# A change to a kernel

A Trainium2 kernel in raw Bass for eight cores. Each change is traced through the code before it is run; then its result is given, and at the end why.

## The inputs

From the reference program:

~~~python
D_MODEL = 1024
BATCH = 8
SEQ = 2048
DEPTH = 1
DEC_BATCH = 4
DEC_SEQ = 4096
PAST_LEN = 128
N_MEM = 256
A_HEADS = 8
A_KV_HEADS = 2
A_GROUP = A_HEADS // A_KV_HEADS
A_HEAD_DIM = 64
A_HALF_WIN = 128
B_GROUPS = ((128, 1), (512, 4), (2048, 16))
B_N_GROUPS = 3
B_HEADS_PER_GROUP = 4
B_HEAD_DIM = 128
M_HEADS = 4
M_HEAD_DIM = 128
N_BRANCH = 3
BRANCH_WIDTH = D_MODEL // 2
D_FF = 4 * D_MODEL
EPS = 1e-6
NEG_INF = -1e30
A_Q_W = A_HEADS * A_HEAD_DIM
A_KV_W = A_KV_HEADS * A_HEAD_DIM
B_W = B_N_GROUPS * B_HEADS_PER_GROUP * B_HEAD_DIM
M_Q_W = M_HEADS * M_HEAD_DIM
GATE_W = N_BRANCH * D_MODEL
PROJ_WIDTHS = (A_Q_W, A_KV_W, A_KV_W, B_W, B_W, B_W, M_Q_W, GATE_W)
IN_WIDTH = A_Q_W + 2 * A_KV_W + 3 * B_W + M_Q_W + GATE_W
kernel_name = 'hybrid_gated_parallel_encoder'
def setup_inputs(seed: int = 0) -> dict:
    key = jax.random.key(seed)
    ks = jax.random.split(key, 24)
    f32 = jnp.float32
    def nrm(k, shape, scale):
        return jax.random.normal(k, shape, f32) * scale
    def gain(k, shape):
        return 1.0 + 0.05 * jax.random.normal(k, shape, f32)
    return {
        'x_prompt': nrm(ks[0], (BATCH, SEQ, D_MODEL), 1.0),
        'x_sample': nrm(ks[1], (DEC_BATCH, DEC_SEQ, D_MODEL), 1.0),
        'mem_prompt': nrm(ks[2], (BATCH, N_MEM, D_MODEL), 1.0),
        'mem_sample': nrm(ks[3], (DEC_BATCH, N_MEM, D_MODEL), 1.0),
        'g_mix': gain(ks[4], (DEPTH, D_MODEL)),
        'g_mem': gain(ks[5], (DEPTH, D_MODEL)),
        'w_in': nrm(ks[6], (DEPTH, D_MODEL, IN_WIDTH), D_MODEL ** -0.5),
        'b_gate': nrm(ks[7], (DEPTH, N_BRANCH, D_MODEL), 0.1),
        'w_mem_kv': nrm(ks[8], (DEPTH, D_MODEL, 2 * M_HEADS * M_HEAD_DIM), D_MODEL ** -0.5),
        'gq_a': gain(ks[9], (DEPTH, A_HEAD_DIM)),
        'gk_a': gain(ks[10], (DEPTH, A_HEAD_DIM)),
        'sink_a': nrm(ks[11], (DEPTH, A_HEADS), 0.5),
        'gq_b': gain(ks[12], (DEPTH, B_HEAD_DIM)),
        'gk_b': gain(ks[13], (DEPTH, B_HEAD_DIM)),
        'gq_m': gain(ks[14], (DEPTH, M_HEAD_DIM)),
        'gk_m': gain(ks[15], (DEPTH, M_HEAD_DIM)),
        'w_branch': nrm(ks[16], (DEPTH, N_BRANCH, BRANCH_WIDTH, D_MODEL), BRANCH_WIDTH ** -0.5),
        'w_out': nrm(ks[17], (DEPTH, D_MODEL, D_MODEL), D_MODEL ** -0.5),
        'g_mlp': gain(ks[18], (DEPTH, D_MODEL)),
        'w_up': nrm(ks[19], (DEPTH, D_MODEL, D_FF), D_MODEL ** -0.5),
        'w_down': nrm(ks[20], (DEPTH, D_FF, D_MODEL), D_FF ** -0.5),
    }
~~~

## The kernel

This version passes the check below. Parts that the changes do not touch are left out, as marked.

~~~python
import numpy as np
import ml_dtypes
from collections import namedtuple
from contextlib import ExitStack
import concourse.bass as bass
import concourse.mybir as mybir
from concourse.bass_utils import run_bass_kernel_spmd
F32 = mybir.dt.float32
BF16 = mybir.dt.bfloat16
AF = mybir.ActivationFunctionType
ALU = mybir.AluOpType
NPBF = ml_dtypes.bfloat16
NT = 4096
D = 1024
NMEM = 512
EPS = 1e-6
TT = 512
NTT = NT // TT
QTA = 256
B_DIL = (1, 4, 16)
C_QA, C_KA, C_VA, C_QB, C_KB, C_VB, C_QM, C_GT = 0, 512, 640, 768, 2304, 3840, 5376, 5888
P_GMIX, P_GMEM, P_GMLP, P_BG, P_GQA, P_GKA, P_GQB, P_GKB, P_GQM, P_GKM, P_SINK, P_HALFB, P_SINKE, P_EDGE, P_N = \
    0, 8, 16, 24, 48, 49, 50, 51, 52, 53, 54, 62, 86, 94, 98
SHIFT_A = 8.0
SHIFT_B = 11.5
SC_A = 0.125
SC_B = float(128 ** -0.5)
# ... lines 28 to 35 left out
NE = 2
NGOB = 5
RB = 3
# ... lines 39 to 44 stand in the diff
        self.eng = eng
        self.passed = {}
    def wait_ge(self, sem, value):
        if value > self.passed.get(id(sem), 0):
            self.eng.wait_ge(sem, value)
            self.passed[id(sem)] = value
# ... lines 51 to 55 left out
    def put(self, kind, *key):
        self.count[kind] = self.count.get(kind, 0) + 1
        self.no[(kind,) + key] = self.count[kind]
        self.items.append((kind,) + key)
class Pump:
    def __init__(self, work, steps):
        self.work, self.rate, self.due, self.i = work, len(work) / steps, 0.0, 0
    def step(self):
        out = []
        self.due += self.rate
        while self.i < len(self.work) and self.i + 0.5 <= self.due:
            out.append(self.work[self.i])
            self.i += 1
        return out
    def rest(self):
        out = self.work[self.i:]
        self.i = len(self.work)
        return out
def weight_tables():
    w = {"kv": ("in", C_KA, 256, 0), "qa": ("in", C_QA, 512, 1), "kb0": ("in", C_KB, 512, 2),
         "mk": ("mem", 0, 512, 0), "mv": ("mem", 512, 512, 1), "qb0": ("in", C_QB, 512, 2),
# ... lines 77 to 81 left out
    following, before, nth, newest = {}, {}, {}, {}
    for name in w:
        slot = w[name][3]
# ... lines 85 to 91 stand in the diff
    units, after = [], {}
    def feat(t, w, wcol, gcol, hd, arr, c, dil=1, row=0):
# ... lines 94 to 118 stand in the diff
        units.append(U("mv", 0, s, "mv", 0, 0, 0, None, 0, 1, 0))
    row = 0
    for name, arr, g, gcol in (("qb0", "QB", 0, P_GQB), ("qm", "QM", 0, P_GQM), ("kb1", "KB", 1, P_GKB),
                               ("qb1", "QB", 1, P_GQB), ("kb2", "KB", 2, P_GKB), ("qb2", "QB", 2, P_GQB)):
        for c in range(4):
            for t in range(NTT):
                feat(t, name, 128 * c, gcol, 128, arr, 4 * g + c, B_DIL[g], row)
            if B_DIL[g] > 1:
                row += 1
    return units, after
# ... lines 129 to 181 left out
def build_program():
    nc = bass.Bass("TRN2", target_bir_lowering=False)
    dt_in = lambda n, s, d=F32: nc.dram_tensor(n, s, d, kind="ExternalInput").ap()
    dt_s = lambda n, s, d=BF16: nc.dram_tensor(n, s, d, kind="Internal").ap()
# ... lines 186 to 189 left out
    w_br_d = dt_in("w_branch", [1536, D])
    w_out_d = dt_in("w_out", [D, D])
    w_up_d = dt_in("w_up", [D, 4096])
    w_dn_d = dt_in("w_down", [4096, D])
    par_d = dt_in("params", [128, P_N])
    ident_d = dt_in("ident", [128, 128], BF16)
    wa_d = dt_in("wa_tab", [128, 8, 384], BF16)
    we_d = dt_in("we_tab", [128, 4, 8, 128], BF16)
# ... lines 198 to 201 left out
    QA = dt_s("sQA", [4, 128, NT])
    KA = dt_s("sKA", [128, NT])
# ... lines 204 to 207 left out
    VB = dt_s("sVB", [3, NT, 512])
    OT = dt_s("sOT", [NTT, 128, 12, TT])
    RD = dt_s("sRD", [NTT, 4, TT], F32)
    H2T = dt_s("sH2T", [NTT, 128, 4, 8 * 128])
    WU = dt_s("sWU", [D, 4096])
    WBR = dt_s("sWBR", [1536, D])
    WOUT = dt_s("sWOUT", [D, D])
    WD = dt_s("sWD", [4096, D])
    with ExitStack() as es:
# ... lines 217 to 231 left out
        def sems(name, count):
            return [sem("%s%d" % (name, i)) for i in range(count)]
        bank = [es.enter_context(nc.psum_tensor("p_b%d" % i, [128, 512], F32)) for i in range(8)]
# ... lines 235 to 240 left out
        wt = ring("wt", 3, [128, 8, 512], BF16, 66, 8)
        MKT = place("MKT", [128, 4, NMEM], BF16, 90)
        MV = place("MV", [128, 4, 512], BF16, 94)
        VA2 = place("VA2", [128, 32, 2, 192], BF16, 98)
# ... lines 245 to 251 left out
        xn = ring("xn", 2, [128, D], BF16, 194, 2)
# ... lines 253 to 260 left out
        KAr = place("KAr", [128, 2, NT], BF16, 154)
        WAt = place("WAt", [128, 8, 384], BF16, 170)
        WEt = place("WEt", [128, 4, 8, 128], BF16, 176)
        qtz = ring("qtz", 2, [128, 4, 2, QTA], BF16, 184, 4)
# ... lines 265 to 267 left out
        Dacc = place("Dacc", [128, 2048], F32, 122)
# ... lines 269 to 273 left out
        rB = place("rB", [128, 512], F32, 152)
# ... lines 275 to 298 left out
        put, no, count = plan.put, plan.no, plan.count
        W, following, preceding, nth = weight_tables()
        units, after = feature_units()
# ... lines 302 to 316 left out
        mem_end = max(i for i, u in enumerate(units) if u.kind == "mv")
# ... lines 318 to 329 left out
        def fill_g(f):
# ... lines 331 to 344 left out
            if k < 3 and c == 3 and t == NTT - 1:
                final_use["g%d" % k] = fill_no[f]
                put("wload", following["g%d" % k])
            gate_late.append(len(gates) - 1)
# ... lines 349 to 360 stand in the diff
            put("xn", j)
            put("xtr", j)
        for j in range(4, 8):
            put("xload", j)
        put("wload", "kb0")
        for ui in range(nu):
            put("proj", ui)
            put("first", ui)
            if final_use[units[ui].w] == ui and units[ui].w in following:
                put("wload", following[units[ui].w])
            if ui >= 2:
                put("rest", ui - 2)
            if ui >= 1:
                for e in after.get(ui - 1, []):
# ... lines 375 to 384 stand in the diff
        steps = []
        groups = [0]
# ... lines 387 to 390 left out
        nqt = NT // QTA
        for qt in range(nqt):
            if 1 <= qt and qt + 1 < nqt:
                ahead.setdefault(len(a_steps) + 1, []).append(("qzload", qt + 1))
# ... lines 395 to 404 left out
        for qt in range(2):
# ... lines 406 to 412 left out
        for qt in range(NTT):
# ... lines 414 to 431 left out
        b_steps, starts, tiles = [], [], []
# ... lines 433 to 461 left out
        for q4 in range(4):
# ... lines 463 to 474 left out
        for si in range(RB, len(starts)):
            ahead.setdefault(starts[si - RB + 1] + 3, []).append(("bload", si))
        tile_first, tile_final = {}, {}
        for i, it in enumerate(b_steps):
            tile_first.setdefault(it["ti"], n_am + i)
            tile_final[it["ti"]] = n_am + i
        g_work = [("g", k, c, t) for k in range(4) for c in range(4) for t in range(NTT)]
        for t in range(NTT):
            for k in (4, 5):
                for c in range(4):
                    g_work.append(("g", k, c, t))
                    if k == 4 and c == 2 and 1 <= t <= 5:
# ... lines 487 to 493 stand in the diff
            fill_g(f)
        while gate_late:
# ... lines 496 to 501 left out
        n_m, n_rows = 8 * NTT, 4 * NTT
        made = [0]
        def merge_step():
            m = made[0]
            if m < n_m:
                if m + 4 < n_m:
                    put("grow", m + 4)
# ... lines 509 to 531 stand in the diff
            if j >= 1:
                put("h2tr", j - 1)
            merge_step()
            put("ystore3", j)
            if j >= 1:
                put("h2store", j - 1)
# ... lines 538 to 543 stand in the diff
            put("dnload", i)
        for t in range(NTT):
            for c in range(32):
# ... lines 547 to 552 left out
                if c == 3 and t + 1 < NTT:
# ... lines 554 to 564 left out
        for i, it in enumerate(steps):
# ... lines 566 to 587 left out
        def tile_parts(ti):
            kind, g, r, p0, S2 = tiles[ti]
# ... lines 590 to 602 left out
        for item in plan.items:
            seen[item[0]] = seen.get(item[0], 0) + 1
            if item[0] in ("bln", "bout"):
                posts_before[item], dposts_before[item] = seen["bpost"], seen["dpost"]
            elif item[0] == "xrs":
                for j in range(item[1], item[2]):
                    no_xrs[j] = no[item]
        s_par, s_ident, s_const, s_va1, s_half, s_sinke = (sem("s_" + n) for n in
                                                           ("par", "ident", "const", "va1", "half", "sinke"))
        s_xt = sems("s_xt", NX)
        s_w = sems("s_w", 3)
        s_xsq, s_xln, s_xrs, s_xnd, s_xnp, s_xtr, s_ht = (sem("s_" + n) for n in
                                                          ("xsq", "xln", "xrs", "xnd", "xnp", "xtr", "ht"))
        s_proj, s_sqa, s_cp, s_sqd, s_va, s_ss, s_ln, s_rs, s_qk = (sem("s_" + n) for n in
                                                                    ("proj", "sqa", "cp", "sqd", "va", "ss", "ln", "rs", "qk"))
        s_sst = sems("s_sst", NSST)
        s_stg = sems("s_stg", 2)
        s_late = sems("s_late", 3)
        s_kar, s_watab, s_zero = sem("s_kar"), sem("s_watab"), sem("s_zero")
        s_qz = sems("s_qz", 2)
        s_score, s_exp, s_maskd, s_maskp, s_pv = (sem("s_" + n) for n in ("score", "exp", "maskd", "maskp", "pv"))
        s_aln, s_ars, s_ao = sem("s_aln"), sem("s_ars"), sem("s_ao")
        s_oa = sems("s_oa", 2)
        s_fill, s_vcp, s_tanh, s_gate = (sem("s_" + n) for n in ("fill", "vcp", "tanh", "gate"))
        s_vst = sems("s_vst", 2)
        s_gob = sems("s_gob", NGOB)
        s_qm = sems("s_qm", 2)
        s_mln, s_mrs, s_mo = sem("s_mln"), sem("s_mrs"), sem("s_mo")
        s_om = sems("s_om", 2)
        s_btab = sem("s_btab")
        s_bq, s_bk, s_bv = sems("s_bq", RB), sems("s_bk", RB), sems("s_bv", RB)
        s_bn, s_bd, s_bln, s_bexp, s_rst, s_rb, s_bout = (sem("s_" + n) for n in
                                                          ("bn", "bd", "bln", "bexp", "rst", "rb", "bout"))
        s_ob = sem("s_ob")
        s_mw = sems("s_mw", 5)
        s_ot = sems("s_ot", 2)
        s_gr = sems("s_gr", NG)
        s_xr, s_y3, s_h2st = sems("s_xr", NXR), sems("s_y3", NXR), sems("s_h2st", NHS)
        s_y, s_yg, s_z1, s_z, s_wa, s_res, s_sq3, s_ln3, s_rs3, s_h2, s_h2tr, s_h2c = (sem("s_" + n) for n in
            ("y", "yg", "z1", "z", "wa", "res", "sq3", "ln3", "rs3", "h2", "h2tr", "h2c"))
        s_wup, s_wdn = sems("s_wup", 4), sems("s_wdn", 4)
        s_hl = sems("s_hl", 2)
        s_x4, s_yst = sems("s_x4", 4), sems("s_yst", 4)
# ... lines 646 to 667 left out
        def tensor_program():
# ... lines 669 to 673 left out
            def scores(i):
# ... lines 675 to 678 left out
                if kind == "A":
                    if it["part"] == 0 and it["c"] == 0:
                        q.wait_ge(s_kar, 64)
                        q.wait_ge(s_zero, 4)
# ... lines 683 to 690 left out
                if kind == "A":
                    kvh, c, k0 = it["c"] // 2, it["c"], 2 * it["qt"]
# ... lines 693 to 710 left out
                elif kind == "R":
                    i2, rr, S2 = it["ti"] % RB, it["rr"], it["S2"]
# ... lines 713 to 716 left out
                else:
                    i2, S2 = it["ti"] % RB, it["S2"]
                    q0 = 64 if S2 == 0 else 0
                    for rr in range(2):
                        for hh in range(4):
                            k0, c0 = 256 * rr + 128 * (1 - S2), 256 * rr + 64 * hh
# ... lines 723 to 726 left out
            def values(i):
# ... lines 728 to 734 left out
                if kind == "A":
# ... lines 736 to 741 left out
                    nb, kvh, k0 = bank[b], it["c"] // 2, 2 * it["qt"]
# ... lines 743 to 779 left out
                elif kind == "R":
                    rr, S2 = it["rr"], it["S2"]
# ... lines 782 to 784 left out
                else:
                    S2 = it["S2"]
                    q0 = 64 if S2 == 0 else 0
                    for rr, g in enumerate(it["gis"]):
                        for hh in range(4):
                            o, c0 = 128 * hh + q0, 256 * rr + 64 * hh
# ... lines 791 to 798 left out
            def denominators(ti):
                first, S2 = tile_first[ti], tiles[ti][4]
# ... lines 801 to 813 left out
                q0 = 64 if S2 == 0 else 0
                for rr in range(2):
                    for hh in range(4):
                        c0 = 256 * rr + 64 * hh
                        h = add(hh, 128 * rr + q0, 64, probs(first + 2)[:, c0:c0 + 64], False, True)
                return h
            for item in plan.items:
                kind, key = item[0], item[1:]
                if kind == "xtr":
# ... lines 823 to 830 left out
                    for kc in range(8):
                        h = pe.transpose(out=bank_t[b][:, kc, :], in_=xn[j % 2][:, kc * 128:(kc + 1) * 128],
                                         identity=ident[:])
                    h.then_inc(s_xtr, 1)
                    freed[b] = [(s_ht, j + 1)]
                elif kind == "proj":
                    ui, = key
                    u = units[ui]
# ... lines 839 to 855 stand in the diff
                    ui, = key
                    b = 5 + ui % 2
# ... lines 858 to 860 left out
                    pe.matmul(bank[b][:, :], lhsT=(ones128 if units[ui].hd == 128 else onesblk)[:], rhs=sqb[ui % NSQ][:],
# ... lines 862 to 867 left out
                elif kind == "fill":
# ... lines 869 to 873 left out
                    q.wait_ge(s_w[W[name][3]], 16 * nth[name])
                    free_bank(b)
                    for kc in range(8):
                        st = dict(start=kc == 0, stop=kc == 7)
# ... lines 878 to 944 left out
        def scalar_program():
# ... lines 946 to 950 left out
            for item in plan.items:
# ... lines 952 to 970 left out
                elif kind == "rest" and units[key[0]].kind == "f":
# ... lines 972 to 978 left out
                    act.activation(out=l[:], in_=l[:], func=AF.Exp, scale=-0.5).then_inc(s_rs, 1)
                elif kind == "score":
# ... lines 981 to 983 left out
                    scale, shift = (SC_A, -SHIFT_A) if it["kind"] == "A" else (SC_B, -SHIFT_B)
                    n = 256 * len(a_sides(it["qt"])) if it["kind"] == "A" and it["part"] == 2 else 512
                    q.wait_ge(s_score, i + 1)
# ... lines 987 to 995 left out
                    act.activation(out=out[:, 0:n], in_=S[:, 0:n], func=AF.Exp, scale=scale, bias=shift).then_inc(s_exp, 1)
                elif kind == "aln":
# ... lines 998 to 1008 left out
                    act.activation(out=r[:], in_=r[:], func=AF.Exp, scale=-1.0).then_inc(s_ars, 1)
                elif kind == "mln":
# ... lines 1011 to 1016 left out
                    act.activation(out=r[:], in_=bank[6 + gi % 2][:, :], func=AF.Ln).then_inc(s_mln, 1)
                    q.wait_ge(s_mln, m)
                    act.activation(out=r[:], in_=r[:], func=AF.Exp, scale=-1.0).then_inc(s_mrs, 1)
                elif kind == "fill" and key[0] in fill_g_no:
# ... lines 1021 to 1026 left out
                    if g <= 2:
                        q.wait_ge(s_om[0], 16 * (NTT // 2))
                    q.wait_ge(s_fill, n + 1)
                    act.activation(out=tgb[n % 2][:], in_=bank[n % 2][:, :], func=AF.Tanh, scale=0.5,
                                   bias=par[:, P_HALFB + j:P_HALFB + j + 1]).then_inc(s_tanh, 1)
                elif kind == "bln":
                    S2, q4 = key
                    n = no[item]
                    if n == 1:
# ... lines 1036 to 1044 stand in the diff
                    x = xr[j % NXR][:]
                    q.wait_ge(s_res, 2 * (j + 1))
                    q.wait_ge(s_sq3, j)
                    act.activation(out=sqj3[:], in_=x, func=AF.Square, accum_out=st3[:, 0, j:j + 1]).then_inc(s_sq3, 1)
                    q.wait_ge(s_sq3, j + 1)
                    act.activation(out=st3[:, 1, j:j + 1], in_=st3[:, 0, j:j + 1], func=AF.Ln, scale=1.0 / D,
                                   bias=EPS).then_inc(s_ln3, 1)
                    q.wait_ge(s_ln3, j + 1)
                    act.activation(out=st3[:, 2, j:j + 1], in_=st3[:, 1, j:j + 1], func=AF.Exp,
                                   scale=-0.5).then_inc(s_rs3, 1)
                    q.wait_ge(s_h2tr, max(j - 1, 0))
                    q.wait_ge(s_rs3, j + 1)
                    act.activation(out=h2[j % 2][:], in_=x, func=AF.Copy, scale=st3[:, 2, j:j + 1]).then_inc(s_h2, 1)
# ... lines 1058 to 1063 left out
        def vector_program():
# ... lines 1065 to 1073 left out
            for item in plan.items:
# ... lines 1075 to 1080 left out
                elif kind == "xtr":
# ... lines 1082 to 1087 left out
                    dve.tensor_tensor(out=dst, in0=bank_t[xtr_bank(j)],
                                      in1=par[:, gcol:gcol + 8].unsqueeze(2).to_broadcast([128, 8, 128]),
                                      op=ALU.mult).then_inc(s_ht, 1)
                elif kind == "first" and key[0] not in sq_a:
                    ui, = key
                    u = units[ui]
                    a = bank[ui % NA]
                    if u.kind == "f":
                        q.wait_ge(s_sqd, sq_d[ui] - 1)
                        q.wait_ge(s_proj, ui + 1)
                        dve.tensor_copy(out=cpb[:], in_=a[:, :]).then_inc(s_cp, 1)
                        q.wait_ge(s_ss, feats[max(ui - NSQ + 1, 0)])
                        q.wait_ge(s_cp, sq_d[ui])
# ... lines 1101 to 1108 stand in the diff
                elif kind == "rest" and units[key[0]].kind == "f":
                    ui, = key
                    u = units[ui]
# ... lines 1112 to 1122 left out
                        o_ap = stg[u.row % 2][:, :].rearrange("p (r pos) -> p r pos", r=u.dil)[:, :, u.t * npl:(u.t + 1) * npl]
                        a_ap = a_ap.rearrange("p (pl r) -> p r pl", r=u.dil)
                        l_ap = l_ap.rearrange("p (pl r) -> p r pl", r=u.dil)
# ... lines 1126 to 1132 stand in the diff
                        dve.memset(qtz[i][0:64, :, 1, :], 0.0).then_inc(s_zero, 1)
                        dve.memset(qtz[i][64:128, :, 0, :], 0.0).then_inc(s_zero, 1)
                elif kind == "score" and key[0] in mask_d:
# ... lines 1136 to 1138 left out
                    if it["kind"] == "A":
                        q.wait_ge(s_pv, probs_free(i))
                        q.wait_ge(s_watab, 32)
# ... lines 1142 to 1173 left out
                elif kind == "apost":
# ... lines 1175 to 1178 left out
                    dve.tensor_tensor(out=o[0:64, c, :], in0=nb[0:64, 0:QTA], in1=r[0:64, :], op=ALU.mult).then_inc(s_ao, 1)
# ... lines 1180 to 1208 left out
                elif kind == "bpost":
                    gi, first, d, hs, HB, nq, nat0, S2 = key
# ... lines 1211 to 1220 left out
                elif kind == "dpost":
                    ti, first = key
                    of, g, r, p0, S2 = tiles[ti]
# ... lines 1224 to 1240 left out
                elif kind == "bout":
                    S2, q4 = key
# ... lines 1243 to 1292 left out
        def gpsimd_program():
            pool, q = nc.gpsimd, Queue(nc.gpsimd)
            for item in plan.items:
                kind, key = item[0], item[1:]
                if kind == "wload":
                    name, = key
                    of, c0, n, slot = W[name]
                    if name in preceding:
# ... lines 1301 to 1328 stand in the diff
                    j, = key
                    q.wait_ge(s_xtr, j - 1)
                    q.wait_ge(s_xrs, no_xrs[j])
                    pool.tensor_scalar(out=xn[j % 2][:], in0=xt[j % NX][:], scalar1=stt[:, 2, j:j + 1], scalar2=1.0,
                                       op0=ALU.mult, op1=ALU.mult).then_inc(s_xnp, 1)
                elif kind == "score" and key[0] in mask_p:
# ... lines 1335 to 1345 left out
                    else:
                        v = P_[:, 0:512].rearrange("p (b q) -> p b q", b=2)
                        m = WSt[:, it["S2"], :, :].rearrange("p b q -> p (b q)").unsqueeze(1).to_broadcast([128, 2, 256])
                        pool.tensor_tensor(out=v, in0=v, in1=m, op=ALU.mult).then_inc(s_maskp, 1)
# ... lines 1350 to 1356 stand in the diff
                elif kind == "merge":
                    t, dc = key
                    m = 8 * t + dc
# ... lines 1360 to 1366 left out
        def sync_program():
            sp, q = nc.sync, Queue(nc.sync)
# ... lines 1369 to 1374 stand in the diff
                Ls = NT // d
                if ti < RB:
                    q.wait_ge(s_pv, n_a)
                else:
                    q.wait_ge(s_score, tile_final[ti - RB] + 1)
                if kind == "R":
                    for rr in range(2):
                        c0 = (r + rr) * 256 + S2 * 128
                        sp.dma_start(out=qtb[i2][:, :, 128 * rr:128 * rr + 128],
                                     in_=QB[8:12, :, c0:c0 + 128].rearrange("c p t -> p c t")).then_inc(s_bq[i2], 16)
# ... lines 1385 to 1389 left out
                    for kc in range(2):
                        src = VB[2, 2048 * kc:2048 * (kc + 1), :].rearrange("(a rr) c -> a rr c", rr=16)[:, r:r + 2, :]
                        sp.dma_start(out=vsl[i2][:, 2 * kc:2 * kc + 2, :], in_=src).then_inc(s_bv[i2], 16)
# ... lines 1393 to 1403 left out
                sp.dma_start(out=qtb[i2][:], in_=KQ(QB, p0, p0 + 256)).then_inc(s_bq[i2], 16)
                for k0, k1, c0 in kparts:
                    sp.dma_start(out=ksl[i2][:, :, c0:c0 + k1 - k0], in_=KQ(KB, k0, k1)).then_inc(s_bk[i2], 16)
# ... lines 1407 to 1413 left out
                for k0, k1, a0, kc in vparts:
                    sp.dma_start(out=vsl[i2][a0:a0 + 64, kc, :], in_=rows(k0, k1)).then_inc(s_bv[i2], 16)
            for item in plan.items:
                kind, key = item[0], item[1:]
                if kind == "xload":
                    j, = key
                    src = x_d[j * 128:(j + 1) * 128, :] if j < 32 else mem_d[(j - 32) * 128:(j - 31) * 128, :]
                    if j >= NX:
                        if j == NX:
                            q.wait_ge(s_xnd, 1)
# ... lines 1424 to 1430 stand in the diff
                    u = units[ui]
                    dest = {"KA": KA, "QA": QA[u.c % 4], "KB": KB[u.c], "QB": QB[u.c], "QM": QM[u.c % 4], "MK": None}[u.arr]
                    if u.arr == "MK":
                        continue
                    if u.dil == 1:
                        k = sst_no[ui]
                        q.wait_ge(s_qk, f_no[ui])
                        sp.dma_start(out=dest[:, u.t * TT:(u.t + 1) * TT], in_=sst[k % NSST][:]).then_inc(s_sst[k % NSST], 16)
                    elif u.t == NTT - 1:
                        q.wait_ge(s_qk, f_no[ui])
                        sp.dma_start(out=dest, in_=stg[u.row % 2][:]).then_inc(s_stg[u.row % 2], 16)
                elif kind == "aload":
# ... lines 1443 to 1464 stand in the diff
                    q.wait_ge(s_ao, 2 * (gi + 1))
                    sp.dma_start(out=OT[qt // 2, :, 0:4, c0:c0 + QTA], in_=oA[qt % 2][:]).then_inc(s_oa[qt % 2], 16)
                elif kind == "qmload":
# ... lines 1468 to 1472 left out
                    else:
                        q.wait_ge(s_score, n_a + 8 * (qt - 1))
                    sp.dma_start(out=qtm[i][:], in_=QM[0:4, :, qt * TT:(qt + 1) * TT].rearrange("c p t -> p c t")
                                 ).then_inc(s_qm[i], 16)
                elif kind == "mstore":
                    qt, gi = key
                    q.wait_ge(s_mo, 4 * (qt + 1))
                    sp.dma_start(out=OT[qt, :, 8:12, :], in_=oM[qt % 2][:]).then_inc(s_om[qt % 2], 16)
# ... lines 1481 to 1486 left out
                elif kind == "btabs":
                    q.wait_ge(s_score, n_a)
                    sp.dma_start(out=WOt[:], in_=wo_d[:, :, :]).then_inc(s_btab, 16)
                    sp.dma_start(out=WSt[:], in_=ws_d[:, :, :, :]).then_inc(s_btab, 16)
                    sp.dma_start(out=WBt[:], in_=wb_d[:, :, :]).then_inc(s_btab, 16)
                elif kind == "bload":
                    b_load(key[0])
                elif kind == "gstore":
# ... lines 1495 to 1497 left out
                    br, dc = divmod(4 * k + c, 8)
                    sp.dma_start(out=GT[t, dc, :, br, :], in_=gob[g % NGOB][:]).then_inc(s_gob[g % NGOB], 16)
# ... lines 1500 to 1506 stand in the diff
                    if n == 1:
# ... lines 1508 to 1514 stand in the diff
                    q.wait_ge(s_bout, no[item])
                    sp.dma_start(out=OT[4 * S2 + q4, :, 4:8, :], in_=OTb[:]).then_inc(s_ob, 16)
                elif kind == "oload":
# ... lines 1518 to 1523 left out
                    ring_landed(q, s_om, NTT)
                    q.wait_ge(s_ob, 16 * (t + 1))
                    q.wait_ge(s_yg, max(24 * (t - 1), 0))
                    sp.dma_start(out=oT[t % 2][:], in_=OT[t]).then_inc(s_ot[t % 2], 16)
                elif kind == "grow":
# ... lines 1529 to 1536 left out
                    sp.dma_start(out=gr[m % NG][:], in_=GT[t, dc]).then_inc(s_gr[m % NG], 16)
                elif kind == "xrow":
# ... lines 1539 to 1542 left out
                    sp.dma_start(out=xr[j % NXR][:], in_=x_d[128 * j:128 * (j + 1), :]).then_inc(s_xr[j % NXR], 16)
                elif kind == "ystore3":
                    j, = key
                    q.wait_ge(s_res, 2 * (j + 1))
                    sp.dma_start(out=y_d[128 * j:128 * (j + 1), :], in_=xr[j % NXR][:]).then_inc(s_y3[j % NXR], 16)
                elif kind == "h2store":
                    j, = key
                    q.wait_ge(s_h2c, j + 1)
                    sp.dma_start(out=H2T[j // 4, :, j % 4, :], in_=h2s[j % NHS][:].rearrange("p c t -> p (c t)")
# ... lines 1552 to 1558 stand in the diff
                                 in_=WU[:, 1024 * i:1024 * (i + 1)].rearrange("(kc p) n -> p kc n", p=128)
# ... lines 1560 to 1566 stand in the diff
                                 ).then_inc(s_wdn[i], 16)
                elif kind == "hload":
                    t, = key
# ... lines 1570 to 1577 left out
                    sp.dma_start(out=h2Tt[t % 2][:].rearrange("p s c t -> p s (c t)"), in_=H2T[t]).then_inc(s_hl[t % 2], 16)
                elif kind == "x4load":
# ... lines 1580 to 1585 left out
                    sp.dma_start(out=x4[:, s, :], in_=y_d[128 * j:128 * (j + 1), :]).then_inc(s_x4[s], 16)
                elif kind == "ystore":
# ... lines 1588 to 1590 left out
                    sp.dma_start(out=y_d[128 * j:128 * (j + 1), :], in_=x4[:, s, :]).then_inc(s_yst[s], 16)
# ... lines 1592 to 1687 left out
~~~

## The check

Each version is built for the chip and then run in the instruction-level simulator with its race detector on. The run must end, and the outputs must be finite and agree with the reference within bounds. A version can fail by a data race, a semaphore race, a deadlock, NaN or inf, wrong values, a read of memory that it has not written, or a refusal by the build. The simulator fills memory that was never written with NaN and refuses most reads of bytes that still belong to an earlier tile. The race detector takes semaphore waits and drains, with what follows from them, as order. Queue order serves between TensorE's matmuls and transposes, except in the row-tile case below; on another engine it does not order a compute instruction's write after an earlier compute instruction's read, whatever the distance. It also counts as data races, when nothing orders them, two engines on one PSUM bank and 32-partition quadrant, reads included; two matmuls from different row tiles of one tiling mode into one bank and quadrant; and two Pool instructions in which different Q7 cores both read or both write the same 16 partitions, the cores being counted from each operand's start partition. A wait on an engine's compute instruction covers its earlier compute instructions. Most reads of SBUF or PSUM bytes last written under another tensor's name are refused, padding included.

## Change 1, to the kernel above

~~~diff
--- before.py
+++ after.py
@@ -39,6 +39,7 @@
 NG = 5
 NXR = 4
 NHS = 3
+W_HALVES = ("qa", "kb0")
 U = namedtuple("U", "kind t s w wcol gcol hd arr c dil row")
 class Queue:
     def __init__(self, eng):
@@ -85,7 +86,7 @@
         if slot in newest:
             following[newest[slot]] = name
             before[name] = newest[slot]
-        nth[name] = nth[newest[slot]] + 1 if slot in newest else 1
+        nth[name] = (nth[newest[slot]] if slot in newest else 0) + (2 if name in W_HALVES else 1)
         newest[slot] = name
     return w, following, before, nth
 def feature_units():
@@ -94,25 +95,21 @@
         units.append(U("f", t, 0, w, wcol, gcol, hd, arr, c, dil, row))
     for t in range(NTT):
         n0 = len(units)
-        if t > 0:
-            feat(t, "kv", 0, P_GKA, 64, "KA", 0)
-        for s in range(4):
-            units.append(U("va", t, s, "kv", 0, 0, 0, None, 0, 1, 0))
-        if t == 0:
-            feat(t, "kv", 0, P_GKA, 64, "KA", 0)
+        units.append(U("va", t, 0, "kv", 0, 0, 0, None, 0, 1, 0))
+        feat(t, "kv", 0, P_GKA, 64, "KA", 0)
         for c in range(4):
             feat(t, "qa", 128 * c, P_GQA, 64, "QA", c)
         for c in range(4):
             feat(t, "kb0", 128 * c, P_GKB, 128, "KB", c)
         js = list(range(4 * t + 4, 4 * t + 8))
         for i, j in enumerate(js):
-            after.setdefault(n0 + i, []).append(("xsq", j))
-            after.setdefault(n0 + 5 + i, []).append(("xn", j))
-            after.setdefault(n0 + 7 + i, []).append(("xtr", j))
-        after.setdefault(n0 + 4, []).append(("xrs", js[0], js[-1] + 1))
-        if t + 1 < NTT:
-            for j in js:
-                after.setdefault(n0 + 8, []).append(("xload", j + 4))
+            after.setdefault(n0 + i // 2, []).append(("xsq", j))
+            after.setdefault(n0 + 2 * i + 1, []).append(("xn", j))
+            after.setdefault(n0 + 2 * i + 2, []).append(("xtr", j))
+            if i % 2 == 1:
+                after[n0 + i // 2].append(("xrs", js[i - 1], js[i] + 1))
+            if t + 1 < NTT:
+                after.setdefault(n0 + 2 * i + 2, []).append(("xload", j + 4))
     for hh in range(4):
         feat(0, "mk", 128 * hh, P_GKM, 128, "MK", hh)
     for s in range(4):
@@ -349,12 +346,12 @@
             while len(gate_late) > 2:
                 put("gstore", gate_late.pop(0))
         v_work = [("v", g, t, s) for g in (2, 1, 0) for t in range(NTT) for s in range(4)]
-        late_p = {108 + 14 * i: i for i in range(13)}
-        late_a = {4 + 22 * i: 13 + i for i in range(8)}
+        late_p = {130 + 6 * i: i for i in range(24)}
+        late_a = {4 + 10 * i: 24 + i for i in range(18)}
         for j in range(4):
             put("xload", j)
-        for name in ("kv", "qa"):
-            put("wload", name)
+        put("wload", "kv")
+        put("wload", "qa")
         for j in range(4):
             put("xsq", j)
             put("xrs", j, j + 1)
@@ -375,10 +372,10 @@
                     put(*e)
             if ui in late_p:
                 put("late", late_p[ui], "P", ui)
-            if ui == mem_end + 8:
-                put("aload")
-                put("qzload", 0)
-                put("qzload", 1)
+            if ui == mem_end + 1:
+                put("zero")
+            if 0 <= ui - mem_end - 4 < 48 and (ui - mem_end - 4) % 6 == 0:
+                put("aload", (ui - mem_end - 4) // 6)
         for k in range(2):
             fill_v(v_work[k])
             put("rest", nu - 2 + k)
@@ -487,7 +484,7 @@
                         g_work.append(("w", t - 1))
             if t == 6:
                 g_work.append(("o",))
-        g_pump = Pump(g_work, len(b_steps) - 4)
+        g_pump = Pump(g_work, len(b_steps) + 1)
         steps += b_steps
         attention_order(plan, b_steps, 2, ahead, g_pump, fill_g)
         for f in g_pump.rest():
@@ -509,23 +506,19 @@
                 put("merge", m // 8, m % 8)
                 if m % 8 == 7 and m // 8 + 2 < NTT:
                     put("oload", m // 8 + 2)
-                if m % 8 == 7 and m // 8 >= 2 and m // 8 - 2 < 4:
-                    put("upload", m // 8 - 2)
+                if m % 8 == 7 and 3 <= m // 8 < 7:
+                    put("upload", m // 8 - 3)
                 made[0] += 1
         put("bln", 1, 0)
         put("rstore", 1, 0)
         for m in range(10):
             merge_step()
-            if m % 2 == 0:
-                q4 = m // 2
-                if q4 >= 1:
-                    put("bout", 1, q4 - 1)
-                    put("bstore", 1, q4 - 1)
-                if q4 < 4:
-                    put("rload", 1, q4)
-                if q4 < 3:
-                    put("bln", 1, q4 + 1)
-                    put("rstore", 1, q4 + 1)
+            if m == 0:
+                put("rload", 1, 0)
+            if m == 9:
+                put("bout", 1, 0)
+                put("bstore", 1, 0)
+                put("rload", 1, 1)
         for j in range(n_rows):
             t, s = divmod(j, 4)
             put("wout", t, s)
@@ -538,6 +531,12 @@
             merge_step()
             if j >= 1 and j + 3 < n_rows:
                 put("xrow", j + 3)
+            if j in (1, 3, 5):
+                q4 = (j + 1) // 2
+                put("bout", 1, q4)
+                put("bstore", 1, q4)
+                if q4 < 3:
+                    put("rload", 1, q4 + 1)
             if j == 4 * NTT - 5:
                 put("hload", 0)
         for i in range(4):
@@ -839,17 +838,22 @@
                     b = ui % NA
                     mem = u.arr == "MK" or u.kind == "mv"
                     src, w = (mhT if mem else hT[u.t]), wt[W[u.w][3]]
-                    q.wait_ge(s_w[W[u.w][3]], 16 * nth[u.w])
-                    q.wait_ge(s_ht, 36 if mem else 4 * u.t + (u.s + 1 if u.kind == "va" else 4))
+                    q.wait_ge(s_w[W[u.w][3]], 16 * (nth[u.w] - (u.w in W_HALVES and u.wcol < 256)))
+                    if u.kind != "va":
+                        q.wait_ge(s_ht, 36 if mem else 4 * u.t + 4)
                     free_bank(b)
-                    for kc in range(8):
-                        st = dict(start=kc == 0, stop=kc == 7)
-                        if u.kind == "f":
-                            h = pe.matmul(bank[b][:, :], lhsT=w[:, kc, u.wcol:u.wcol + 128], rhs=src[:, kc, :], **st)
-                        else:
-                            c0, n = (128, 128) if u.kind == "va" else (0, 512)
-                            h = pe.matmul(bank[b][:, 0:n], lhsT=src[:, kc, 128 * u.s:128 * u.s + 128],
-                                          rhs=w[:, kc, c0:c0 + n], **st)
+                    for s in range(4 if u.kind == "va" else 1):
+                        if u.kind == "va":
+                            q.wait_ge(s_ht, 4 * u.t + s + 1)
+                        for kc in range(8):
+                            st = dict(start=kc == 0, stop=kc == 7)
+                            if u.kind == "f":
+                                h = pe.matmul(bank[b][:, :], lhsT=w[:, kc, u.wcol:u.wcol + 128], rhs=src[:, kc, :], **st)
+                            elif u.kind == "va":
+                                h = pe.matmul(bank[b][:, 128 * s:128 * s + 128], lhsT=src[:, kc, 128 * s:128 * s + 128],
+                                              rhs=w[:, kc, 128:256], **st)
+                            else:
+                                h = pe.matmul(bank[b][:, :], lhsT=src[:, kc, 128 * u.s:128 * u.s + 128], rhs=w[:, kc, :], **st)
                     h.then_inc(s_proj, 1)
                     freed[b] = [(s_qk, f_no[ui])] if u.kind == "f" else [(s_va, v_no[ui])]
                 elif kind == "rest" and units[key[0]].kind == "f":
@@ -1036,9 +1040,11 @@
                         q.wait_ge(s_om[1], 16 * (NTT // 2))
                     q.wait_ge(s_rst, 16 * (n - 1))
                     q.wait_ge(s_bd, dposts_before[item])
-                    act.activation(out=rB[:], in_=Dacc[:, q4 * 512:(q4 + 1) * 512], func=AF.Ln).then_inc(s_bln, 1)
+                    d = Dacc[:, q4 * 512:(q4 + 1) * 512] if S2 == 0 else Dacc[:]
+                    r = rB[:] if S2 == 0 else Dacc[:]
+                    act.activation(out=r, in_=d, func=AF.Ln).then_inc(s_bln, 1)
                     q.wait_ge(s_bln, n)
-                    act.activation(out=rB[:], in_=rB[:], func=AF.Exp, scale=-1.0).then_inc(s_bexp, 1)
+                    act.activation(out=r, in_=r, func=AF.Exp, scale=-1.0).then_inc(s_bexp, 1)
                 elif kind == "wout":
                     t, s = key
                     j = 4 * t + s
@@ -1101,8 +1107,8 @@
                         dve.tensor_tensor(out=sqb[ui % NSQ][:], in0=cpb[:], in1=cpb[:], op=ALU.mult).then_inc(s_sqd, 1)
                     elif u.kind == "va":
                         q.wait_ge(s_proj, ui + 1)
-                        dve.tensor_copy(out=VA2[:, 4 * u.t + u.s, :, 64:128],
-                                        in_=a[:, 0:128].rearrange("p (k c) -> p k c", k=2)).then_inc(s_va, 1)
+                        dve.tensor_copy(out=VA2[:, 4 * u.t:4 * u.t + 4, :, 64:128],
+                                        in_=a[:, :].rearrange("p (s k c) -> p s k c", s=4, k=2)).then_inc(s_va, 1)
                     else:
                         q.wait_ge(s_proj, ui + 1)
                         dve.tensor_copy(out=MV[:, u.s, :], in_=a[:, :]).then_inc(s_va, 1)
@@ -1126,7 +1132,7 @@
                     q.wait_ge(s_rs, f_no[ui])
                     dve.scalar_tensor_tensor(out=o_ap, in0=a_ap, scalar=par[:, u.gcol:u.gcol + 1], in1=l_ap, op0=ALU.mult,
                                              op1=ALU.mult).then_inc(s_qk, 1)
-                elif kind == "aload":
+                elif kind == "zero":
                     q.wait_ge(s_ht, 36)
                     q.wait_ge(s_proj, mem_end + 1)
                     for i in range(2):
@@ -1301,28 +1307,32 @@
                         p = preceding[name]
                         q.wait_ge(s_fill if p[0] == "g" or p[:2] == "vb" else s_proj, final_use[p] + 1)
                     elif name == "qa":
-                        q.wait_ge(s_xt[3], 16)
+                        q.wait_ge(s_xt[1], 16)
                     src = (w_in_d if of == "in" else w_mkv_d)[:, c0:c0 + n].rearrange("(kc p) c -> p kc c", p=128)
-                    pool.dma_start(out=wt[slot][:, :, 0:n], in_=src).then_inc(s_w[slot], 16)
+                    if name in W_HALVES:
+                        pool.dma_start(out=wt[slot][:, :, 0:256], in_=src[:, :, 0:256]).then_inc(s_w[slot], 16)
+                        pool.dma_start(out=wt[slot][:, :, 256:512], in_=src[:, :, 256:512]).then_inc(s_w[slot], 16)
+                    else:
+                        pool.dma_start(out=wt[slot][:, :, 0:n], in_=src).then_inc(s_w[slot], 16)
                 elif kind == "late":
                     i, of, at = key
                     if of == "P":
                         q.wait_ge(s_proj, at + 1)
                     else:
                         q.wait_ge(s_score, at)
-                    if i < 8:
-                        pool.dma_start(out=WU[128 * i:128 * (i + 1), :], in_=w_up_d[128 * i:128 * (i + 1), :]
-                                       ).then_inc(s_late[0], 16)
-                    elif i < 11:
-                        r0 = 512 * (i - 8)
-                        pool.dma_start(out=WBR[r0:r0 + 512, :], in_=w_br_d[r0:r0 + 512, :]).then_inc(s_late[1], 16)
-                    elif i < 13:
-                        r0 = 512 * (i - 11)
-                        pool.dma_start(out=WOUT[r0:r0 + 512, :], in_=w_out_d[r0:r0 + 512, :]).then_inc(s_late[1], 16)
-                    else:
-                        r0 = 512 * (i - 13)
-                        pool.dma_start(out=WD[r0:r0 + 512, :], in_=w_dn_d[r0:r0 + 512, :]).then_inc(s_late[2], 16)
-                elif kind == "aload":
+                    if i < 16:
+                        r0 = 64 * i
+                        pool.dma_start(out=WU[r0:r0 + 64, :], in_=w_up_d[r0:r0 + 64, :]).then_inc(s_late[0], 16)
+                    elif i < 22:
+                        r0 = 256 * (i - 16)
+                        pool.dma_start(out=WBR[r0:r0 + 256, :], in_=w_br_d[r0:r0 + 256, :]).then_inc(s_late[1], 16)
+                    elif i < 26:
+                        r0 = 256 * (i - 22)
+                        pool.dma_start(out=WOUT[r0:r0 + 256, :], in_=w_out_d[r0:r0 + 256, :]).then_inc(s_late[1], 16)
+                    else:
+                        r0 = 256 * (i - 26)
+                        pool.dma_start(out=WD[r0:r0 + 256, :], in_=w_dn_d[r0:r0 + 256, :]).then_inc(s_late[2], 16)
+                elif kind == "zero":
                     pool.memset(VA2[:, :, :, 0:64], 1.0).then_inc(s_va1, 1)
                     pool.memset(VA2[:, :, :, 128:192], 1.0).then_inc(s_va1, 1)
                 elif kind == "xn" and key[0] >= 1:
@@ -1350,7 +1360,7 @@
                 elif kind == "mwload":
                     i, = key
                     dst, k, src = (wbr[i], i, WBR) if i < 3 else (wout[i - 3], i - 3, WOUT)
-                    q.wait_ge(s_late[1], 80)
+                    q.wait_ge(s_late[1], 160)
                     q.wait_ge(s_fill, merge_w[i])
                     pool.dma_start(out=dst[:], in_=src[512 * k:512 * (k + 1), :].rearrange("(kc p) n -> p kc n", p=128)
                                    ).then_inc(s_mw[i], 16)
@@ -1369,6 +1379,15 @@
             sp.dma_start(out=par[:, 0:P_HALFB], in_=par_d[:, 0:P_HALFB]).then_inc(s_par, 16)
             sp.dma_start(out=par[:, P_EDGE:P_EDGE + 4], in_=par_d[:, P_EDGE:P_EDGE + 4]).then_inc(s_par, 16)
             sp.dma_start(out=ident[:], in_=ident_d[:, :]).then_inc(s_ident, 16)
+            def qz_load(qt):
+                i, q0 = qt % 2, qt * QTA
+                q.wait_ge(s_zero, 4)
+                if qt >= 2:
+                    q.wait_ge(s_score, 12 * (qt - 1))
+                sp.dma_start(out=qtz[i][0:64, :, 0, :], in_=QA[0:4, 0:64, q0:q0 + QTA].rearrange("c p t -> p c t")
+                             ).then_inc(s_qz[i], 16)
+                sp.dma_start(out=qtz[i][64:128, :, 1, :], in_=QA[0:4, 64:128, q0:q0 + QTA].rearrange("c p t -> p c t")
+                             ).then_inc(s_qz[i], 16)
             def b_load(ti):
                 kind, g, r, p0, S2 = tiles[ti]
                 i2, d = ti % RB, B_DIL[g]
@@ -1424,7 +1443,7 @@
                         else:
                             q.wait_ge(s_xnp, j - NX)
                     elif j >= 4:
-                        q.wait_ge(s_xt[3], 16)
+                        q.wait_ge(s_w[1], 16 if j < 6 else 32)
                     sp.dma_start(out=xt[j % NX][:], in_=src).then_inc(s_xt[j % NX], 16)
                 elif kind == "rest" and units[key[0]].kind == "f":
                     ui, = key
@@ -1443,22 +1462,19 @@
                     ring_landed(q, s_sst, a_stores)
                     q.wait_ge(s_xnp, n_xn)
                     q.wait_ge(s_proj, mem_end + 1)
-                    for kvh in range(2):
-                        for hf in range(2):
-                            sp.dma_start(out=KAr[64 * hf:64 * hf + 64, kvh, :], in_=KA[64 * kvh:64 * kvh + 64, :]
-                                         ).then_inc(s_kar, 16)
-                    sp.dma_start(out=WAt[:], in_=wa_d[:, :, :]).then_inc(s_watab, 16)
-                    sp.dma_start(out=WEt[:], in_=we_d[:, :, :, :]).then_inc(s_watab, 16)
+                    i, = key
+                    if i < 4:
+                        kvh, hf = divmod(i, 2)
+                        sp.dma_start(out=KAr[64 * hf:64 * hf + 64, kvh, :], in_=KA[64 * kvh:64 * kvh + 64, :]
+                                     ).then_inc(s_kar, 16)
+                    elif i == 4:
+                        sp.dma_start(out=WAt[:], in_=wa_d[:, :, :]).then_inc(s_watab, 16)
+                    elif i == 5:
+                        sp.dma_start(out=WEt[:], in_=we_d[:, :, :, :]).then_inc(s_watab, 16)
+                    else:
+                        qz_load(i - 6)
                 elif kind == "qzload":
-                    qt, = key
-                    i, q0 = qt % 2, qt * QTA
-                    q.wait_ge(s_zero, 4)
-                    if qt >= 2:
-                        q.wait_ge(s_score, 12 * (qt - 1))
-                    sp.dma_start(out=qtz[i][0:64, :, 0, :], in_=QA[0:4, 0:64, q0:q0 + QTA].rearrange("c p t -> p c t")
-                                 ).then_inc(s_qz[i], 16)
-                    sp.dma_start(out=qtz[i][64:128, :, 1, :], in_=QA[0:4, 64:128, q0:q0 + QTA].rearrange("c p t -> p c t")
-                                 ).then_inc(s_qz[i], 16)
+                    qz_load(key[0])
                 elif kind == "astore":
                     qt, gi = key
                     c0 = qt % 2 * QTA
@@ -1500,7 +1516,11 @@
                 elif kind == "rstore":
                     S2, q4 = key
                     q.wait_ge(s_bexp, no[item])
-                    sp.dma_start(out=RD[4 * S2 + q4], in_=rB[0:128:32, :]).then_inc(s_rst, 16)
+                    if S2 == 0:
+                        sp.dma_start(out=RD[q4], in_=rB[0:128:32, :]).then_inc(s_rst, 16)
+                    else:
+                        sp.dma_start(out=RD[4:8].rearrange("t h q -> h t q"),
+                                     in_=Dacc[0:128:32, :].rearrange("h (t q) -> h t q", t=4)).then_inc(s_rst, 16)
                 elif kind == "rload":
                     S2, q4 = key
                     n = no[item]
@@ -1508,7 +1528,7 @@
                         q.wait_ge(s_mo, 4 * NTT)
                         q.wait_ge(s_score, n_am)
                     q.wait_ge(s_bout, n - 1)
-                    q.wait_ge(s_rst, 16 * n)
+                    q.wait_ge(s_rst, 16 * min(n, 5))
                     sp.dma_start(out=Rb[:], in_=RD[4 * S2 + q4:4 * S2 + q4 + 1].to_broadcast([128, 4, TT])).then_inc(s_rb, 16)
                 elif kind == "bstore":
                     S2, q4 = key
@@ -1552,7 +1572,7 @@
                                  ).then_inc(s_h2st[j % NHS], 16)
                 elif kind == "upload":
                     i, = key
-                    q.wait_ge(s_late[0], 128)
+                    q.wait_ge(s_late[0], 256)
                     q.wait_ge(s_ob, 16 * NTT)
                     ring_landed(q, s_gob, len(gates))
                     sp.dma_start(out=wup[:, :, 1024 * i:1024 * (i + 1)],
@@ -1560,7 +1580,7 @@
                                  ).then_inc(s_wup[i], 16)
                 elif kind == "dnload":
                     i, = key
-                    q.wait_ge(s_late[2], 128)
+                    q.wait_ge(s_late[2], 256)
                     q.wait_ge(s_wa, 64)
                     sp.dma_start(out=wdn[:, 8 * i:8 * (i + 1), :],
                                  in_=WD[1024 * i:1024 * (i + 1), :].rearrange("(c p) n -> p c n", p=128)
~~~

### Trace

1. The hunks in order.
   - `W_HALVES`: `nth` of "qa" and "kb0" grows by 2 instead of 1.
   - `feature_units`: one "va" unit per t (was four), KA after it; xsq, xrs, xn, xtr and xload are respread.
   - Plan: late pieces 24 + 18; a "zero" item; eight "aload" items; `g_pump` rate.
   - Tail: one `bln`/`rstore` for S2=1; `bout`/`bstore`/`rload` moved to m=0, m=9 and rows j=1, 3, 5; `upload` moved later.
   - TensorE: `s_w` wait by half; va runs four groups in one bank.
   - ScalarE: in-place Ln/Exp on all of `Dacc`. VectorE: a four-block copy to VA2; the "zero" key.
   - GpSimd: two DMAs on one `s_w[slot]`; smaller late pieces; `s_late[1]` 160.
   - Sync: `qz_load`; xload waits on `s_w[1]`; split aload; `RD` store; `min(n, 5)`; `s_late` 256.

2. Weight counts. "qa" is first in slot 1, so `nth` is 2. "kb0" is first in slot 2, also 2. "qb0" follows in slot 2 with 3, so its wait is 48, and 32 + 16 = 48 increments exist. In slot 1 "mv" gets 3 likewise. The totals agree.

3. The half waits. Pool issues `wt[slot][:, :, 0:256]` and then `wt[slot][:, :, 256:512]`, each with `.then_inc(s_w[slot], 16)`, and no wait stands between them. For wcol 0 and 128 the PE waits for `16 * (nth - 1)` = 16; for 256 and 384 it waits for 32. Can 16 be reached by anything other than the first half? Both DMAs are in flight on one semaphore, each as +1 steps from up to 16 engines that finish independently. The Trainium skill's DMA page says that with two in-flight DMAs on one semaphore a wait for the first one's total may pass on early completions of the second, before the first has landed. It also says two DMAs through the same engine or queue are not ordered. So eight increments from each could meet the 16.

4. Does another wait close it? Before the first qa feature (unit 2, wcol 0) the PE waits on `s_w[1]` at 16 and on `s_ht` at 4. `s_ht` counts VectorE's transposed x and does not follow from the qa DMA. The first `Queue` wait on `s_w[1]` by the PE at 32 comes with unit 4, after the reads of units 2 and 3. Nothing printed closes the first two. For kb0, units 6 and 7 repeat the pattern on `s_w[2]`.

5. The xload waits: `q.wait_ge(s_w[1], 16 if j < 6 else 32)`. For j=4 and 5, SP waits for 16 on the same semaphore while both halves can be outstanding. This is the same ambiguity on a second engine, although here it only paces the load and protects no bytes. j=6 and 7 wait for the full 32, which is sound.

6. Is there a cycle at the start? wload qa waits for `s_xt[1]` at 16, from xload 1, which SP issues with no wait. xload 4 then waits for qa. No cycle shows there.

7. va bank. Four groups write columns 128s to 128s+127 of one bank, each with start at kc=0. A start clears the whole bank's written bits, but group s is complete before group s+1 begins, and clearing leaves data intact. Group 3's kc=0 overwrites only its own columns. The increment comes on the last matmul, so VectorE reads after all four. The 512 fp32 columns fill 2 KiB exactly. The copy shapes are both [128, 4, 2, 64]. `v_no` is made on left-out lines, so later `s_va` totals cannot be checked.

8. x spreading at t=0 (n0=0): after unit 0 come xsq 4, xsq 5, xrs(4,6); after unit 1 xn 4, xsq 6, xsq 7, xrs(6,8); after unit 2 xtr 4, xload 8; xn 5 follows unit 3. Each xload j+4 follows its xn j. At t=7, j runs 32 to 35 with no further load. The order holds.

9. Late pieces: 16 of 64 rows of WU (1024), 6 of 256 of WBR (1536), 4 of WOUT (1024), 16 of WD (4096): 42 = 24 + 18. The semaphore totals are 256, 160 and 256, matching the new waits. There are 8*9 + 8 + 192 = 272 units, and the last late_p key is 130 + 138 = 268, so it is reached.

10. aload: indices 0 to 7, at mem_end+4 up to +46. Four inc `s_kar` (64), two inc `s_watab` (32), and two run `qz_load` 0 and 1 after `s_zero` 4. `zero` keeps the memsets' waits on `s_ht` 36 and `s_proj`. All consumers wait for full totals.

11. S2=1 reciprocals. The fifth bln waits for `s_rst` 64 and the dposts; Exp waits for `s_bln` 5; rstore waits for `s_bexp` 5 and brings `s_rst` to 80; rloads 5 to 8 wait for min(n, 5)*16 = 80. Source and target are both 4 by 4 by 512. `oload` 4 needs `s_ob` 80, from bstore (1,0) at m=9. With two merge steps a row, oload 5 falls at m=31 in row 10, after bstore (1,3) in row 5, and upload 0 also falls there. Overlap of `Dacc`, `Rb` or `OTb` with row buffers rests on left-out lines.

12. Weighing. The bank sharing and the moved tail hold on the printed lines. The half-weight waits do not: the value 16 on `s_w[1]` and on `s_w[2]` can be met by different increments of two unordered DMAs. The associated read of `wt[...][:, kc, 0:256]` would also be unprotected, but the ambiguous wait comes before the read. The residual doubt is whether the detector treats two DMAs of one Pool queue as completing in order, which the skill denies. A semaphore race on `s_w[1]` is forecast.

Verdict before the run: it fails with a semaphore race (chance of passing: 21 in 100).

### Result

The version failed with a semaphore race.

~~~text
SemaphoreRace: SP (I-192) waits for semaphore $115 s_w1 >= 16, which can be met by Pool (I-2024) (incremented it to 16) and also by Pool (I-2025) (incremented it to 32): on hardware the wait may pass after either.
~~~

## Trying a fix

Steps 3 and 5 found it: SP (I-192) is the `xload` wait for 16, and Pool I-2024 and I-2025 are the "qa" halves on `s_w1`. The second half must be issued only after the first has landed; one wait on Pool also orders "kb0" on `s_w[2]`.

~~~diff
--- before.py
+++ after.py
@@ -1312,4 +1312,5 @@
                     if name in W_HALVES:
                         pool.dma_start(out=wt[slot][:, :, 0:256], in_=src[:, :, 0:256]).then_inc(s_w[slot], 16)
+                        q.wait_ge(s_w[slot], 16 * (nth[name] - 1))
                         pool.dma_start(out=wt[slot][:, :, 256:512], in_=src[:, :, 256:512]).then_inc(s_w[slot], 16)
                     else:
~~~

The second half's increments now follow the 16 that every first-half wait counts, on SP and on TensorE, for both slots. Totals stay 32, so later weights keep their counts. Pool waits only for its own DMA already issued, so no cycle arises. No semaphore or memory is added. The remaining risk is a second fault hidden behind this one, likely in the moved tail or the respread start, which rest partly on left-out lines. Chance of passing: 77 in 100.

The patched version passed the check.

The run confirms that Pool's wait between the halves clears the report; the patched version was not run on a chip. It cures the fault, since the 16 can only come from the first half. It adds more order than the readers need: the halves are no longer in flight together, and Pool's later work waits behind the first. TensorE can still start on the first half. For "kb0" the same line serves, but no run tested that alone.

## Why change 1 failed

The rule that decides the case is in the Trainium skill's DMA page: of a count shared by two DMAs in flight, only the full total says which bytes have landed. Before the change each name was one copy and added 16 to its slot's semaphore, so a wait for 16 had one meaning.

The TensorE wait for 16 guards reads of `wt` columns 0 to 255, so a chip could multiply by weights not yet landed. That harm was not run.

The trace in hindsight. The forecast was right. Step 3 decided it, and step 5 found the SP wait.

Step 9 is false: "8*9 + 8 + 192 = 272 units". Each t gives 1 va, 1 KA, 4 qa and 4 kb0, which is 10, so the sum is 8*10 + 4 mk + 4 mv + 192 = 280. The last key, 268, is still reached.

Step 10's "All consumers wait for full totals" rested on left-out lines for `s_qz`. Step 11 left its overlap question to such lines too.

The failing run settles the doubt in step 12: the two Pool DMAs are not taken as ordered. The TensorE waits of step 4, on `s_w[1]` and on `s_w[2]`, are not named by the message; the patched version leaves them as they are and gives their 16 one meaning.

To carry over. When one load is split into two DMAs so that a consumer can start on the first part, check that each part still in flight has its own semaphore, or that the second is issued only after a wait for the first or after every wait for the lower count has passed, and look at every wait for the lower count, pacing waits on other engines included.
